# A change to a kernel

A Trainium2 kernel in Tile. Each change is traced through the code before it is run; then its result is given, and at the end why.

## The inputs

From the reference program:

~~~python
D_MODEL = 2048
BATCH = 1
SEQ = 256
DEPTH = 2
CHUNK = 64
EPS = 1e-6
N_EVEN = (DEPTH + 1) // 2
N_ODD = DEPTH // 2
GMLP_BLOCK = 128
A_HEADS = 8
A_HEAD_DIM = D_MODEL // 2 // A_HEADS
D_A = A_HEADS * A_HEAD_DIM
POOL_WINDOWS = (2, 4, 8, 16)
B_GROUPS = len(POOL_WINDOWS)
B_GROUP_DIM = D_MODEL // 2 // B_GROUPS
D_B = B_GROUPS * B_GROUP_DIM
C_HEADS = 16
Q_LORA = 512
KV_LORA = 512
NOPE_DIM = 128
ROPE_DIM = 64
V_DIM = 128
ROPE_THETA = 10000.0
Q_BLOCK = 128
D_FF = -(-8 * D_MODEL // (3 * 256)) * 256
kernel_name = "hybrid_gmlp_pool_mla_stream_trunk"
_drawn_inputs = setup_inputs
def setup_inputs(seed: int = 0) -> dict:
    key = jax.random.key(seed)
    ks = jax.random.split(key, 24)
    f32 = jnp.float32
    def w(k, shape, fan_in):
        return jax.random.normal(k, shape, f32) * (fan_in ** -0.5)
    def gain(k, shape):
        return 1.0 + 0.05 * jax.random.normal(k, shape, f32)
    return {
        'x': jax.random.normal(ks[0], (BATCH, SEQ, D_MODEL), f32),
        'g_mix': gain(ks[1], (DEPTH, D_MODEL)),
        'g_ffn': gain(ks[2], (DEPTH, D_MODEL)),
        'g_final': gain(ks[3], (D_MODEL,)),
        'w_in_ab': w(ks[4], (N_EVEN, D_MODEL, 2 * D_A + D_B), D_MODEL),
        'g_v': gain(ks[5], (N_EVEN, D_A)),
        'w_s': w(ks[6], (N_EVEN, A_HEADS, GMLP_BLOCK, GMLP_BLOCK), GMLP_BLOCK),
        'b_s': 1.0 + 0.1 * jax.random.normal(ks[7], (N_EVEN, A_HEADS, GMLP_BLOCK), f32),
        'w_pool': w(ks[8], (N_EVEN, B_GROUPS, B_GROUP_DIM, B_GROUP_DIM), B_GROUP_DIM),
        'pool_scale': 1.0 + 0.1 * jax.random.normal(ks[9], (N_EVEN, D_B), f32),
        'w_out_ab': w(ks[10], (N_EVEN, D_A + D_B, D_MODEL), D_A + D_B),
        'w_in_c': w(ks[11], (N_ODD, D_MODEL, Q_LORA + KV_LORA + ROPE_DIM), D_MODEL),
        'g_cq': gain(ks[12], (N_ODD, Q_LORA)),
        'g_ckv': gain(ks[13], (N_ODD, KV_LORA)),
        'w_uq': w(ks[14], (N_ODD, Q_LORA, C_HEADS * (NOPE_DIM + ROPE_DIM)), Q_LORA),
        'w_ukv': w(ks[15], (N_ODD, KV_LORA, C_HEADS * (NOPE_DIM + V_DIM)), KV_LORA),
        'w_out_c': w(ks[16], (N_ODD, C_HEADS * V_DIM, D_MODEL), C_HEADS * V_DIM),
        'w_gate': w(ks[17], (DEPTH, D_MODEL, D_FF), D_MODEL),
        'w_up': w(ks[18], (DEPTH, D_MODEL, D_FF), D_MODEL),
        'w_down': w(ks[19], (DEPTH, D_FF, D_MODEL), D_FF),
    }
def setup_inputs(seed=0):
    import zlib
    import numpy as np
    out = dict(_drawn_inputs(seed))
    spreads = {}
    factors = {'g_v': 3.106, 'g_cq': 8.0, 'g_ckv': 6.845}
    for name, (base, spread) in spreads.items():
        noise = np.random.default_rng([zlib.crc32(name.encode()), seed]).standard_normal(out[name].shape)
        drawn = base * np.exp(spread * noise) if base else spread * noise
        out[name] = __import__('jax').numpy.asarray(drawn.astype(out[name].dtype))
    for name, factor in factors.items():
        out[name] = (out[name] * factor).astype(out[name].dtype)
    return out
~~~

## The kernel

This version passes the check below. Parts that the changes do not touch are left out, as marked.

~~~python
from contextlib import ExitStack
import concourse.bass as bass
import concourse.tile as tile
from concourse import mybir
from concourse._compat import with_exitstack
from concourse.masks import make_identity
F32 = mybir.dt.float32
F32R = mybir.dt.float32r
AF = mybir.ActivationFunctionType
ALU = mybir.AluOpType
AX = mybir.AxisListType
P = 128
D = 2048
T = 256
KD = D // P
DFF = 5632
NF = DFF // P
PARTS = (4, 4, 3)
SEVEN = (3, 5, 7)
AHEAD = 2
EPS = 1e-6
NH = 16
SM = (128 + 64) ** -0.5
WIN = (2, 4, 8, 16)
SPLIT = 1024
@with_exitstack
def trunk(ctx: ExitStack, tc: tile.TileContext, a: dict, out: bass.AP):
    nc = tc.nc
    pool = lambda name, bufs, **kw: ctx.enter_context(tc.tile_pool(name=name, bufs=bufs, **kw))
    const = pool("const", 1)
    big = pool("big", 1)
    raws = pool("raws", 3)
    whs = pool("whs", 6)
# ... lines 34 to 36 left out
    ps_mm = pool("ps_mm", 4, space=bass.MemoryType.PSUM)
    ps_sm = pool("ps_sm", 4, space=bass.MemoryType.PSUM)
    def stage(**bufs):
        st = ExitStack()
        return st, *(st.enter_context(tc.tile_pool(name=n, bufs=b)) for n, b in bufs.items())
    def ev(shape, dtype=F32):
        return evs.tile([P, *shape], dtype, name="ev")
    x = big.tile([P, 2, D], F32, name="x")
    xs = big.tile([P, KD, 2 * T], F32R, name="xs")
    pending = []
    gains = const.tile([P, a["gains"].shape[1]], F32, name="gains")
    nc.scalar.dma_start(out=gains, in_=a["gains"])
    rope_c = const.tile([P, T], F32, name="rope_c")
    rope_s = const.tile([P, T], F32, name="rope_s")
    cnt = const.tile([P, 16], F32, name="cnt")
    g_at = {}
    at = 0
# ... lines 54 to 56 left out
    def gain(name, i):
        return gains[:, g_at[name] + i:g_at[name] + i + 1]
    ones = const.tile([P, P], F32, name="ones")
    nc.vector.memset(ones, 1.0)
    ident = const.tile([P, P], F32, name="ident")
    make_identity(nc, ident)
    mhalf = const.tile([P, 2], F32, name="mhalf")
    nc.vector.memset(mhalf, -0.5)
    half = const.tile([P, 2], F32, name="half")
    nc.vector.memset(half, 0.5)
    warm = const.tile([P, 1], F32, name="warm")
    nc.scalar.activation(out=warm, in_=ones[:, 0:1], func=AF.Gelu_apprx_tanh)
    ps = ps_sm.tile([P, 512], F32, name="sm")
    for _ in range(10):
        nc.tensor.matmul(ps[:, :P], lhsT=ones, rhs=ones, start=True, stop=True)
    def split_weights(src, n):
        raw = raws.tile([P, 2 * SPLIT], F32, name="raw")
        nc.sync.dma_start(out=raw[:, :n], in_=src)
        return split_raw(raw, n)
    def split_raw(raw, n, step=SPLIT):
        parts = []
        for o in range(0, n, step):
            m = min(step, n - o)
            wh = whs.tile([P, SPLIT], F32R, name="wh")
            wl = wls.tile([P, SPLIT], F32R, name="wl")
            nc.scalar.activation(out=wh[:, :m], in_=raw[:, o:o + m], func=AF.Copy)
            nc.vector.tensor_tensor(out=wl[:, :m], in0=raw[:, o:o + m], in1=wh[:, :m].bitcast(F32), op=ALU.subtract)
            parts.append((wh, wl, m))
        return parts
    def column(w, nk, moving):
        ps = ps_mm.tile([P, 2 * T], F32, name="mm")
        k = 0
        for o in range(0, nk * P, 2 * SPLIT):
            n = min(2 * SPLIT, nk * P - o)
            for wh, wl, m in split_weights(w[:, o:o + n], n):
                for j in range(m // P):
                    product(ps, wh[:, j * P:(j + 1) * P], wl[:, j * P:(j + 1) * P], moving[:, k, :], k == 0, k == nk - 1)
                    k += 1
                    if k % 4 == 0:
                        next_pending()
        return ps
    def next_pending(n=1):
        for _ in range(min(n, len(pending))):
            pending.pop(0)()
    def product(ps, wh, wl, mv, first, last):
        if last and not first:
            nc.tensor.matmul(ps[:, :T], lhsT=wl, rhs=mv[:, :T], start=False, stop=False)
            nc.tensor.matmul(ps, lhsT=wh, rhs=mv, start=False, stop=True)
        else:
            nc.tensor.matmul(ps, lhsT=wh, rhs=mv, start=first, stop=False)
            nc.tensor.matmul(ps[:, :T], lhsT=wl, rhs=mv[:, :T], start=False, stop=last)
    def short_product(ps, wh, wl, mv, first, last):
        nc.tensor.matmul(ps[:, :T], lhsT=wh, rhs=mv[:, :T], start=first, stop=False)
        nc.tensor.matmul(ps[:, :T], lhsT=wh, rhs=mv[:, T:], start=False, stop=False)
        nc.tensor.matmul(ps[:, :T], lhsT=wl, rhs=mv[:, :T], start=False, stop=last)
    def columns(w, nk, nm, moving):
        per = (2 * SPLIT) // (nk * P)
        for m0 in range(0, nm, per):
            n = min(per, nm - m0)
            parts = split_weights(w[:, m0 * nk * P:(m0 + n) * nk * P], n * nk * P)
            for i in range(n):
                ps = ps_mm.tile([P, 2 * T], F32, name="mm")
# ... lines 119 to 124 left out
    def gather_halves(ps):
        c = ev([T])
        nc.scalar.activation(out=c, in_=ps[:, T:], func=AF.Copy)
        s = ev([T])
        nc.vector.tensor_tensor(out=s, in0=ps[:, :T], in1=c, op=ALU.add)
        return s
    def split_into(dst, src, scale=None):
        if scale is None:
            nc.scalar.activation(out=dst[:, :T], in_=src, func=AF.Copy)
            nc.vector.tensor_tensor(out=dst[:, T:], in0=src, in1=dst[:, :T].bitcast(F32), op=ALU.subtract)
        else:
            nc.scalar.activation(out=dst[:, :T], in_=src, func=AF.Copy, scale=scale)
            nc.vector.scalar_tensor_tensor(out=dst[:, T:], in0=src, scalar=scale, in1=dst[:, :T].bitcast(F32),
                                           op0=ALU.mult, op1=ALU.subtract)
    def add_square(acc, src, first):
        if first:
            nc.scalar.activation(out=acc, in_=src, func=AF.Square)
        else:
            sq = ev([T])
            nc.scalar.activation(out=sq, in_=src, func=AF.Square)
            nc.vector.tensor_tensor(out=acc, in0=acc, in1=sq, op=ALU.add)
    def rstd_of(accs, n):
        ps = ps_sm.tile([P, 512], F32, name="sm")
        for t in range(2):
            for i, acc in enumerate(accs):
                nc.tensor.matmul(ps[:, t:t + 1], lhsT=acc[:, t * P:(t + 1) * P], rhs=ones[:, 0:1], start=i == 0, stop=i == len(accs) - 1)
        v = stat.tile([P, 2], F32, name="rstd_v")
        nc.vector.tensor_scalar(out=v, in0=ps[:, :2], scalar1=1.0 / n, scalar2=EPS, op0=ALU.mult, op1=ALU.add)
        tok = stat.tile([P, 2], F32, name="rtok")
        nc.gpsimd.tensor_tensor(out=tok, in0=v, in1=mhalf, op=ALU.pow)
        return tok
    def spread(tok):
        ps = ps_sm.tile([P, 512], F32, name="sm")
        for t in range(2):
            nc.tensor.matmul(ps[:, t * P:(t + 1) * P], lhsT=tok[:, t:t + 1].broadcast_to([P, P]), rhs=ident, start=True, stop=True)
        return ps[:, :T]
    def kept(ps, scale=1.0):
        r = stat.tile([P, T], F32, name="rstd")
        nc.scalar.activation(out=r, in_=ps, func=AF.Copy, scale=scale)
        return r
    def token_product(ps, hi, lo, wh, wl, first, last):
        nc.tensor.matmul(ps, lhsT=hi, rhs=wh, start=first, stop=False)
        nc.tensor.matmul(ps, lhsT=hi, rhs=wl, start=False, stop=False)
        nc.tensor.matmul(ps, lhsT=lo, rhs=wh, start=False, stop=last)
    def block(parts, i):
        wh, wl, _ = parts[i // 2]
        s = slice(i % 2 * 512, i % 2 * 512 + 512)
        return wh[:, s], wl[:, s]
    def token_halves(nk, moving, evict, chunks):
        held = []
        for t in range(2):
            ps = ps_mm.tile([P, 512], F32, name="mm")
            for k in range(nk):
                if t == 0 and k % 4 == 0:
                    held.append(next(chunks))
                hi = moving[:, k, t * P:(t + 1) * P]
                lo = moving[:, k, T + t * P:T + (t + 1) * P]
                token_product(ps, hi, lo, *block(held[k // 4], k % 4), k == 0, k == nk - 1)
            evict(t, ps)
    def token_major(w, k0, nk, blocks, moving, evict, chunks=None):
        for c in blocks:
            pss = [ps_mm.tile([P, 512], F32, name="mm") for _ in range(2)]
            for i in range(0, nk, 4):
                if chunks is None:
                    parts = split_weights(w[c, :, (k0 + i) * 512:(k0 + i + 4) * 512], 2048)
                else:
                    parts = next(chunks)
                for k in range(i, i + 4):
                    wh, wl = block(parts, k - i)
                    for t in range(2):
                        hi = moving[:, k, t * P:(t + 1) * P]
                        lo = moving[:, k, T + t * P:T + (t + 1) * P]
                        token_product(pss[t], hi, lo, wh, wl, k == 0, k == nk - 1)
                next_pending(2)
            evict(c, pss)
    def turned(src, put):
        pt = ps_sm.tile([P, 512], F32, name="sm")
        for j in range(2):
            for t in range(2):
                o = j * T + t * P
                nc.tensor.transpose(pt[:, o:o + P], src(t, j), ident)
        put(pt)
    def into_trunk(w, k0, nk, moving, g, sums, chunks=None, scaled=None):
        def turn(m, src):
            def put(pt):
                for j in range(2):
                    split_into(xs[:, m + j, :], pt[:, j * T:(j + 1) * T], gain(g, m + j))
            def put_pair(pt):
                xg = ev([2, T])
                for j in range(2):
                    nc.scalar.activation(out=xg[:, j, :], in_=pt[:, j * T:(j + 1) * T], func=AF.Copy, scale=gain(g, m + j))
                seven = m // 2 in SEVEN
                if seven:
                    a11, a21, a12, a22 = xg[:, 0, :P], xg[:, 0, P:], xg[:, 1, :P], xg[:, 1, P:]
                    f = ev([3, P])
                    s1, s2, s4 = (f[:, i, :] for i in range(3))
                    nc.vector.tensor_tensor(out=s1, in0=a21, in1=a22, op=ALU.add)
                    nc.vector.tensor_tensor(out=s2, in0=s1, in1=a11, op=ALU.subtract)
                    nc.vector.tensor_tensor(out=a21, in0=a11, in1=a21, op=ALU.subtract)
                    nc.vector.tensor_tensor(out=s4, in0=a12, in1=s2, op=ALU.subtract)
                nc.scalar.activation(out=xs[:, m:m + 2, :T], in_=xg, func=AF.Copy)
                nc.vector.tensor_tensor(out=xs[:, m:m + 2, T:], in0=xg, in1=xs[:, m:m + 2, :T].bitcast(F32), op=ALU.subtract)
                if not seven:
                    return
                q = scaled["forms"][:, SEVEN.index(m // 2), :, :, :]
                nc.scalar.activation(out=q[:, 0, :, :], in_=f, func=AF.Copy)
                nc.vector.tensor_tensor(out=q[:, 1, :, :], in0=f, in1=q[:, 0, :, :].bitcast(F32), op=ALU.subtract)
            turned(src, put_pair if scaled else put)
        def turn_scaled(c):
            xn = []
            def two(m):
                for t in range(2 if m == 0 else 0):
                    e = ev([512])
                    nc.scalar.activation(out=e, in_=x[:, t, c * 512:(c + 1) * 512], func=AF.Copy, scale=scaled["by"][:, t:t + 1])
                    xn.append(e)
                turn(4 * c + m, lambda t, j: xn[t][:, (m + j) * P:(m + j + 1) * P])
            pending.extend([lambda: two(0), lambda: two(2)])
        def evict(c, pss):
            s = slice(c * 512, (c + 1) * 512)
            for t in range(2):
                nc.vector.tensor_tensor(out=x[:, t, s], in0=pss[t], in1=x[:, t, s], op=ALU.add)
            if g is None:
                return
            for t in range(2):
                sq = ev([512])
                nc.scalar.activation(out=sq, in_=x[:, t, s], func=AF.Square, accum_out=sums[:, t, c:c + 1])
            if g == "final":
                for t in range(2):
                    nc.vector.tensor_tensor(out=x[:, t, s], in0=x[:, t, s], in1=gfin[:, s], op=ALU.mult)
            elif scaled is None:
                for m in (4 * c, 4 * c + 2):
                    pending.append(lambda m=m: turn(m, lambda t, j: x[:, t, (m + j) * P:(m + j + 1) * P]))
            elif c == 2:
                scaled["by"], scaled["back"] = trunk_rstd(sums[:, :, :3], 1536, back=True)
                for b in range(3):
                    turn_scaled(b)
            elif c == 3:
                turn_scaled(3)
        if g != "final":
            token_major(w, k0, nk, range(4), moving, evict, chunks)
            return
        def finish(t, ps):
            s = slice(1536, 2048)
            y = x[:, t, s]
            nc.vector.tensor_tensor(out=y, in0=ps, in1=y, op=ALU.add)
            sq = ev([512])
            nc.scalar.activation(out=sq, in_=y, func=AF.Square, accum_out=sums[:, t, 3:4])
            v = stat.tile([P, 1], F32, name="rstd_s")
            nc.vector.tensor_reduce(out=v, in_=sums[:, t, :], axis=AX.X, op=ALU.add)
            nc.vector.tensor_scalar(out=v, in0=v, scalar1=1.0 / D, scalar2=EPS, op0=ALU.mult, op1=ALU.add)
            r = stat.tile([P, 1], F32, name="rtok")
            nc.gpsimd.tensor_tensor(out=r, in0=v, in1=mhalf[:, 0:1], op=ALU.pow)
            for c in (0, 2, 1, 3):
                z = x[:, t, c * 512:(c + 1) * 512]
                if c < 2:
                    nc.scalar.activation(out=z, in_=z, func=AF.Copy, scale=r)
                elif c == 2:
                    nc.vector.tensor_scalar(out=z, in0=z, scalar1=r, scalar2=None, op0=ALU.mult)
                else:
                    nc.vector.scalar_tensor_tensor(out=z, in0=z, scalar=r, in1=gfin[:, s], op0=ALU.mult, op1=ALU.mult)
                nc.sync.dma_start(out=out[:, t, c * 512:(c + 1) * 512], in_=z)
        token_major(w, k0, nk, range(3), moving, evict, chunks)
        token_halves(nk, moving, finish, chunks)
    def trunk_rstd(sums, n=D, back=False):
        v = stat.tile([P, 2], F32, name="rstd_s")
        nc.vector.tensor_reduce(out=v, in_=sums, axis=AX.X, op=ALU.add)
        nc.vector.tensor_scalar(out=v, in0=v, scalar1=1.0 / n, scalar2=EPS, op0=ALU.mult, op1=ALU.add)
        tok = stat.tile([P, 2], F32, name="rtok")
        nc.gpsimd.tensor_tensor(out=tok, in0=v, in1=mhalf, op=ALU.pow)
        if not back:
            return tok
        inv = stat.tile([P, 2], F32, name="rback")
        nc.gpsimd.tensor_tensor(out=inv, in0=v, in1=half, op=ALU.pow)
        return tok, inv
    def hidden():
        return big.tile([P, KD, 2 * T], F32R, name="hid")
    def forms():
        return big.tile([P, len(SEVEN), 2, 3, P], F32R, name="ckv")
    gfin = None
    def token_sums():
        return stat.tile([P, 2, 4], F32, name="tsum")
    vg = big.tile([P, 2, 1024], F32, name="ckv")
    vss = stat.tile([P, 2, 2], F32, name="vss")
    sums = big.tile([P, 8 + KD, T], F32, name="hid")
    acc, sq, xin = sums[:, :4, :], sums[:, 4:8, :], sums[:, 8:, :]
    pss = [[ps_mm.tile([P, 512], F32, name="mm") for t in range(2)] for c in range(2)]
    for k0 in range(0, KD, 2):
        raw = raws.tile([P, 2 * SPLIT], F32, name="raw")
        if k0 == 0:
            for k in range(2):
                nc.sync.dma_start(out=xin[:, k, :], in_=a["x"][:, k, :])
                for c in range(2 * k, 2 * k + 2):
                    nc.sync.dma_start(out=raw[:, c * 512:(c + 1) * 512], in_=a["w_v0"][0][:, c * 512:(c + 1) * 512])
        else:
            nc.sync.dma_start(out=xin[:, k0:k0 + 2, :], in_=a["x"][:, k0:k0 + 2, :])
            nc.sync.dma_start(out=raw, in_=a["w_v0"][k0 // 2])
        step = SPLIT if k0 else 512
        for k in (k0, k0 + 1):
            split_into(xs[:, k, :], xin[:, k, :], gain("mix0", k))
            parts = split_raw(raw[:, (k - k0) * 1024:(k - k0 + 1) * 1024], 1024, step)
            for c in range(2):
                wh, wl, _ = parts[c * 512 // step]
                s = slice(c * 512 % step, c * 512 % step + 512)
                for t in range(2):
                    hi = xs[:, k, t * P:(t + 1) * P]
                    lo = xs[:, k, T + t * P:T + (t + 1) * P]
                    nc.tensor.matmul(pss[c][t], lhsT=hi, rhs=wh[:, s], start=k == 0, stop=False)
# ... lines 332 to 355 left out
    vv = stat.tile([P, 2], F32, name="vv")
    nc.vector.tensor_tensor(out=vv, in0=vss[:, :, 0], in1=vss[:, :, 1], op=ALU.add)
    nc.vector.tensor_scalar(out=vv, in0=vv, scalar1=1.0 / 1024, scalar2=EPS, op0=ALU.mult, op1=ALU.add)
    vr = stat.tile([P, 2], F32, name="vr")
# ... lines 360 to 362 left out
    PAD = 16
    st, att, qpool = stage(att=1, qpool=2)
    pa = att.tile([P, 2, PAD + T], F32, name="pa")
    pb = att.tile([P, 2, PAD + T], F32, name="pb")
# ... lines 367 to 369 left out
    diff = big.tile([P, 4, 2 * T], F32R, name="sums")
    def pool_group(g, z):
# ... lines 372 to 376 left out
        d = att.tile([P, 2, T], F32, name="dd")
        nc.vector.scalar_tensor_tensor(out=d, in0=cur[:, :, PAD:], scalar=1.0 / win, in1=z[:, :, PAD:], op0=ALU.mult, op1=ALU.subtract)
        h = stat.tile([P, 2, 16], F32, name="head")
# ... lines 380 to 383 left out
    def pool_product(g):
        parts = split_weights(a["w_pool"][:, g * 512:(g + 1) * 512], 512)
        wh, wl, _ = parts[0]
        for i in range(2):
            ps = ps_mm.tile([P, 2 * T], F32, name="mm")
            for k in range(2):
                s = slice((i * 2 + k) * P, (i * 2 + k + 1) * P)
                short_product(ps, wh[:, s], wl[:, s], diff[:, 2 * (g % 2) + k, :], k == 0, k == 1)
            m = 2 * g + i
            split_into(ab[:, 8 + m, :], ps[:, :T], gain("pool", m))
    for g in range(4):
        z = qpool.tile([P, 2, PAD + T], F32, name="qn")
# ... lines 396 to 405 left out
    for m in range(8):
# ... lines 407 to 409 left out
        ps = column(a["w_u0"][m], KD, xs)
# ... lines 411 to 416 left out
        mix = ps_sm.tile([P, 512], F32, name="sm")
# ... lines 418 to 425 left out
    st.close()
    sums, scaled = token_sums(), {"forms": forms()}
    into_trunk(a["w_o0"], 0, KD, ab, "ffn0", sums, scaled=scaled)
    def quad_seven(raw):
        sums = big.tile([P, 2048], F32, name="sums")
        sub = lambda out, p, q: nc.vector.tensor_tensor(out=out, in0=p, in1=q, op=ALU.subtract)
        b = [raw[:, i * 512:(i + 1) * 512] for i in range(4)]
        t1, t3, t2, t4 = (sums[:, i * 512:(i + 1) * 512] for i in range(4))
        sub(sums[:, :1024], raw[:, 512:1536], raw[:, :1024])
        parts = split_raw(raw[:, 1024:], 1024)
        nc.vector.tensor_tensor(out=t2, in0=t3, in1=b[0], op=ALU.add)
        sub(t4, b[3], t2)
        parts += split_raw(sums[:, 1024:], 1024)
        parts += split_raw(raw[:, :512], 512)
        parts += split_raw(sums[:, :1024], 1024)
        return dict(zip(("b22", "b21", "t2", "t4", "b11", "", "t1", "t3"), (block(parts, i) for i in range(8))))
    def quad_eight(raw):
        parts = split_raw(raw, 2048)
        return dict(zip(("b11", "b12", "b22", "b21"), (block(parts, i) for i in range(4))))
    def chunks_of(layer):
        wgu, wd = a[f"w_gu{layer}"], a[f"w_d{layer}"]
        todo = []
        at = 0
        for n in PARTS:
            for c in range(at, at + n):
                for j in range(KD // 2):
                    todo.append((wgu[c, j], quad_seven if j in SEVEN else quad_eight))
            for c in range(4):
                for i in range(0, 4 * n, 4):
                    todo.append((wd[c, :, (4 * at + i) * 512:(4 * at + i + 4) * 512], lambda raw: split_raw(raw, 2048)))
            at += n
        ready = []
        for n in range(len(todo)):
            while len(ready) <= AHEAD and todo:
                src, split = todo.pop(0)
                raw = raws.tile([P, 2 * SPLIT], F32, name="raw")
                nc.sync.dma_start(out=raw, in_=src)
                ready.append(split(raw))
            yield ready.pop(0)
    def feed_forward(layer, sums, scaled, g_next):
        chunks = chunks_of(layer)
        forms = scaled["forms"]
        f = None
        after = token_sums()
        at = 0
        st, hds = stage(hds=2)
        copy = lambda ps: (e := ev([512]), nc.scalar.activation(out=e, in_=ps, func=AF.Copy))[0]
        add = lambda out, p, q: nc.vector.tensor_tensor(out=out, in0=p, in1=q, op=ALU.add)
        for part, n in enumerate(PARTS):
            hid = hidden()
            for c in range(n):
                c11, c12, c21, c22 = (ps_mm.tile([P, 512], F32, name="mm") for _ in range(4))
                open_ = set()
                def sum_into(ps, left, right, last):
                    token_product(ps, *left, *right, id(ps) not in open_, last)
                    open_.add(id(ps))
                for j in range(KD // 2):
                    w = next(chunks)
                    lasting = j == KD // 2 - 1
                    x11, x21, x12, x22 = ((xs[:, k, t * P:(t + 1) * P], xs[:, k, T + t * P:T + (t + 1) * P])
                                          for k in (2 * j, 2 * j + 1) for t in range(2))
                    if j not in SEVEN:
                        for xk, bg, bu in (((x11, x21), "b11", "b12"), ((x12, x22), "b21", "b22")):
                            for x_t, pg, pu in ((xk[0], c11, c12), (xk[1], c21, c22)):
                                sum_into(pg, x_t, w[bg], False)
                                sum_into(pu, x_t, w[bu], pu is c22 and xk[0] is x12 and j == max(set(range(KD // 2)) - set(SEVEN)))
                    else:
                        if j == SEVEN[0]:
                            p1, p6, p5, p7 = (ps_sm.tile([P, 512], F32, name="sm") for _ in range(4))
                        q = forms[:, SEVEN.index(j)]
                        s1, s2, s4 = ((q[:, 0, i, :], q[:, 1, i, :]) for i in range(3))
                        sum_into(c11, x12, w["b21"], lasting)
                        sum_into(c12, s4, w["b22"], lasting)
                        sum_into(c21, x22, w["t4"], lasting)
                        sum_into(p1, x11, w["b11"], lasting)
                        sum_into(p6, s2, w["t2"], lasting)
                        sum_into(p5, s1, w["t1"], lasting)
                        sum_into(p7, x21, w["t3"], lasting)
                    if j in (1, 2):
                        next_pending(2)
                    if j == KD // 2 - 2:
                        e22 = copy(c22)
                if f is None:
                    f = stat.tile([P, 2], F32, name="factor")
                    nc.vector.tensor_tensor(out=f, in0=trunk_rstd(sums), in1=scaled["back"], op=ALU.mult)
                e11, e12, e21, u2 = copy(c11), copy(c12), copy(c21), copy(p6)
                u4 = ev([512])
                add(e11, p1, e11)
                add(u2, p1, u2)
                add(u4, p5, u2)
                add(u2, p7, u2)
                add(e21, u2, e21)
                add(u2, p5, u2)
                add(e12, u4, e12)
                add(e22, u2, e22)
                hd = []
                for t, (g, u) in enumerate(((e11, e12), (e21, e22))):
                    nc.scalar.activation(out=g, in_=g, func=AF.Silu, scale=f[:, t:t + 1])
                    h = hds.tile([P, 512], F32, name="hd")
                    nc.vector.scalar_tensor_tensor(out=h, in0=u, scalar=f[:, t:t + 1], in1=g, op0=ALU.mult, op1=ALU.mult)
                    hd.append(h)
                for m in (0, 2):
                    def put(pt, hid=hid, m=4 * c + m):
                        pair = hid[:, m:m + 2, :]
                        src = pt.rearrange("p (j t) -> p j t", j=2)
                        nc.scalar.activation(out=pair[:, :, :T], in_=src, func=AF.Copy)
                        nc.vector.tensor_tensor(out=pair[:, :, T:], in0=src, in1=pair[:, :, :T].bitcast(F32), op=ALU.subtract)
                    pending.append(lambda m=m, hd=hd, put=put: turned(lambda t, j: hd[t][:, (m + j) * P:(m + j + 1) * P], put))
            final = part == len(PARTS) - 1
            if final and g_next == "final":
                nonlocal gfin
                gfin = big.tile([P, D], F32, name="sums")
                nc.scalar.dma_start(out=gfin, in_=a["g_final"].broadcast_to([P, D]))
            into_trunk(None, 0, 4 * n, hid, g_next if final else None, after, chunks)
            at += n
        st.close()
        return after
    sums = feed_forward(0, sums, scaled, "mix1")
    def rotated(s):
        y = ev([T])
        for f, t in ((slice(0, 64), slice(64, 128)), (slice(64, 128), slice(0, 64))):
            nc.vector.tensor_tensor(out=y[t], in0=s[f], in1=rope_s[f], op=ALU.mult)
        u = ev([T])
        nc.vector.tensor_tensor(out=u, in0=s, in1=rope_c, op=ALU.mult)
        return u, y
    os_ = hidden()
    cq = big.tile([P, 4, 2 * T], F32R, name="sums")
    ckv = big.tile([P, 4, 2 * T], F32R, name="ckv")
    st, att, qpool = stage(att=1, qpool=2)
    kz = att.tile([P, 2, T], F32, name="dd")
    nc.vector.memset(kz, 0.0)
    acc_kv = att.tile([P, T], F32, name="pa")
    rx = None
    for m in range(4):
        ps = column(a["w_ckv"][m], KD, xs)
# ... lines 561 to 576 left out
    acc_q = att.tile([P, T], F32, name="pb")
    for m in range(4):
        ps = column(a["w_cq"][m], KD, xs)
# ... lines 580 to 587 left out
    kv = big.tile([P, 2 * NH * T], F32, name="xs")
    kn = kv[:, :NH * T].rearrange("p (h t) -> p h t", h=NH)
    vt = kv[:, NH * T:].rearrange("p (t c) -> p t c", t=2)
    for m, ps in columns(a["w_kn"], 4, NH, ckv):
# ... lines 592 to 594 left out
        if m == 3:
            rqs = kept(spread(tok), SM)
    def evict_v1(c, pss):
        for t in range(2):
            nc.scalar.activation(out=vt[:, t, c * 512:(c + 1) * 512], in_=pss[t], func=AF.Copy, scale=rkv_tok[:, t:t + 1])
    token_major(a["w_v1"], 0, 4, range(4), ckv, evict_v1)
    def scores(h, qn, qr):
        ps = ps_sm.tile([P, 512], F32, name="sm")
# ... lines 603 to 609 left out
        mx = stat.tile([P, 2], F32, name="mx")
        nc.vector.tensor_reduce(out=mx[:, 0:1], in_=ps[:, 0:P], axis=AX.X, op=ALU.max, negate=True)
        nc.vector.tensor_reduce(out=mx[:, 1:2], in_=ps[:, P:P + T], axis=AX.X, op=ALU.max, negate=True)
        pr = att.tile([P, 384], F32, name=("pa", "pb")[h % 2])
        sm = stat.tile([P, 2], F32, name="sm")
        nc.scalar.activation(out=pr[:, 0:P], in_=ps[:, 0:P], func=AF.Exp, bias=mx[:, 0:1], accum_out=sm[:, 0:1])
        nc.scalar.activation(out=pr[:, P:384], in_=ps[:, P:384], func=AF.Exp, bias=mx[:, 1:2], accum_out=sm[:, 1:2])
        rs = stat.tile([P, 2], F32, name="rsum")
# ... lines 618 to 621 left out
    def transposed(pr):
        pt = ps_sm.tile([P, 512], F32, name="sm")
        for i in range(3):
            nc.tensor.transpose(pt[:, i * P:(i + 1) * P], pr[:, i * P:(i + 1) * P], ident)
        prt = ev([384])
        nc.scalar.activation(out=prt, in_=pt[:, :384], func=AF.Copy)
        return prt
    def values(h, prt):
        o = ps_sm.tile([P, 512], F32, name="sm")
        nc.tensor.matmul(o[:, :T], lhsT=vt[:, 0, h * P:(h + 1) * P], rhs=prt[:, 0:T], start=True, stop=False)
        nc.tensor.matmul(o[:, P:T], lhsT=vt[:, 1, h * P:(h + 1) * P], rhs=prt[:, T:384], start=False, stop=True)
        split_into(os_[:, h, :], o[:, :T])
    q_tiles = columns(a["w_q"], 4, 24, cq)
    queries, probs = {}, {}
    for p in range(10):
        if p < 8:
            qn = qpool.tile([P, 2, T], F32, name="qn")
            qr = qpool.tile([P, T], F32, name="qr")
# ... lines 640 to 658 left out
    sums, scaled = token_sums(), {"forms": forms()}
    xs = big.tile([P, KD, 2 * T], F32R, name="xs")
    into_trunk(a["w_o1"], 0, KD, os_, "ffn1", sums, scaled=scaled)
    feed_forward(1, sums, scaled, "final")
GAINS = [("mix0", 16), ("mix1", 16), ("ffn0", 16), ("ffn1", 16), ("v", 8), ("pool", 8), ("cq", 4), ("ckv", 4)]
def _laid_out(i):
    import numpy as np
    def tiles(w):
        k, m = w.shape
        return np.ascontiguousarray(w.reshape(k // P, P, m // P, P).transpose(2, 1, 0, 3))
    def rows(w):
        return np.ascontiguousarray(tiles(w).transpose(1, 0, 2, 3).reshape(P, -1))
    def wide(w):
        k, m = w.shape
        return np.ascontiguousarray(w.reshape(k // P, P, m // 512, 512).transpose(2, 1, 0, 3).reshape(m // 512, P, -1))
    def flat(t):
        return t.reshape(t.shape[0], P, -1)
    def gain(v):
        return v.reshape(-1, P).T
    o = {}
    o["x"] = np.ascontiguousarray(i["x"][0].T.reshape(KD, P, T).transpose(1, 0, 2))
    parts = {"mix0": i["g_mix"][0], "mix1": i["g_mix"][1], "ffn0": i["g_ffn"][0], "ffn1": i["g_ffn"][1],
             "v": i["g_v"][0], "pool": i["pool_scale"][0], "cq": i["g_cq"][0], "ckv": i["g_ckv"][0]}
# ... lines 682 to 693 left out
    o["w_kr"] = flat(tiles(np.concatenate([w[:, 1024:1056]] * 2 + [w[:, 1056:]] * 2, axis=1)))[0]
    w = i["w_uq"][0].reshape(512, NH, 192)
    cols = []
    for p in range(8):
        cols += [w[:, 2 * p, :128], w[:, 2 * p + 1, :128], *(w[:, h, f:f + 32] for f in (128, 160) for h in (2 * p, 2 * p + 1))]
    o["w_q"] = rows(np.concatenate(cols, axis=1))
    w = i["w_ukv"][0].reshape(512, NH, 256)
    o["w_kn"] = rows(w[:, :, :128].reshape(512, -1))
    o["w_v1"] = wide(w[:, :, 128:].reshape(512, -1))
    o["w_o1"] = wide(i["w_out_c"][0])
    for l in range(2):
        g, u = (i[n][l].reshape(KD // 2, 2, P, DFF // 512, 512) for n in ("w_gate", "w_up"))
        o[f"w_gu{l}"] = np.ascontiguousarray(np.stack([g[:, 0], u[:, 0], u[:, 1], g[:, 1]]).transpose(3, 1, 2, 0, 4)).reshape(DFF // 512, KD // 2, P, -1)
        o[f"w_d{l}"] = wide(i["w_down"][l])
    t = np.arange(T, dtype=np.float32)
    inv = np.float32(10000.0) ** (-np.arange(0, 64, 2, dtype=np.float32) / np.float32(64))
    ang = (t[:, None] * inv[None, :]).astype(np.float32).T
    o["rope_c"] = np.ascontiguousarray(np.tile(np.cos(ang), (4, 1)))
    o["rope_s"] = np.ascontiguousarray(np.concatenate([np.sin(ang)] * 2 + [-np.sin(ang)] * 2))
    o["cnt"] = np.ascontiguousarray(np.broadcast_to(1.0 / np.arange(1, 17, dtype=np.float32), (P, 16)))
    return o
def kernel(**inputs):
    import numpy as np
    import concourse.bacc as bacc
    from concourse.bass_utils import run_bass_kernel_spmd
    laid = _laid_out({k: np.asarray(v) for k, v in inputs.items()})
    nc = bacc.Bacc("TRN2", target_bir_lowering=False, num_devices=1)
    arrays, args = {}, {}
    for name, v in laid.items():
        arrays[f"in_{name}"] = v
        args[name] = nc.dram_tensor(f"in_{name}", v.shape, mybir.dt.from_np(v.dtype), kind="ExternalInput").ap()
    out = nc.dram_tensor("out_0", (P, 2, D), F32, kind="ExternalOutput").ap()
# ... lines 726 to 731 left out
~~~

## The check

Each version is built for the chip and then run in the instruction-level simulator with its race detector on. The run must end, and the outputs must be finite and agree with the reference within bounds. A version can fail by a data race, a semaphore race, a deadlock, NaN or inf, wrong values, a read of memory that it has not written, or a refusal by the build. The simulator fills memory that was never written with NaN and refuses most reads of bytes that still belong to an earlier tile. Tile gives a tile its slot at its first write; tiles of one tag take their slots in the order in which the code first writes them, while other ready work may be reordered; a deadlock over slots is found when the kernel is built. The race detector takes semaphore waits and drains, with what follows from them, as order. Queue order serves between TensorE's matmuls and transposes, except in the row-tile case below; on another engine it does not order a compute instruction's write after an earlier compute instruction's read, whatever the distance. It also counts as data races, when nothing orders them, two engines on one PSUM bank and 32-partition quadrant, reads included; two matmuls from different row tiles of one tiling mode into one bank and quadrant; and two Pool instructions in which different Q7 cores both read or both write the same 16 partitions, the cores being counted from each operand's start partition. A wait on an engine's compute instruction covers its earlier compute instructions. Most reads of SBUF or PSUM bytes last written under another tensor's name are refused, padding included.

## Change 1, to the kernel above

~~~diff
--- before.py
+++ after.py
@@ -17,6 +17,7 @@
 NF = DFF // P
 PARTS = (4, 4, 3)
 SEVEN = (3, 5, 7)
+SEVEN_DOWN = {4: (3, 5), 3: (3,)}
 AHEAD = 2
 EPS = 1e-6
 NH = 16
@@ -197,6 +198,8 @@
                         token_product(pss[t], hi, lo, wh, wl, k == 0, k == nk - 1)
                 next_pending(2)
             evict(c, pss)
+    copy = lambda ps: (e := ev([512]), nc.scalar.activation(out=e, in_=ps, func=AF.Copy))[0]
+    add = lambda out, p, q: nc.vector.tensor_tensor(out=out, in0=p, in1=q, op=ALU.add)
     def turned(src, put):
         pt = ps_sm.tile([P, 512], F32, name="sm")
         for j in range(2):
@@ -204,7 +207,22 @@
                 o = j * T + t * P
                 nc.tensor.transpose(pt[:, o:o + P], src(t, j), ident)
         put(pt)
-    def into_trunk(w, k0, nk, moving, g, sums, chunks=None, scaled=None):
+    def split_pair(dst, src, q=None):
+        if q is not None:
+            a11, a21, a12, a22 = src[:, 0, :P], src[:, 0, P:], src[:, 1, :P], src[:, 1, P:]
+            f = ev([q.shape[2], P])
+            s1, s2, s4 = (f[:, i, :] for i in range(3))
+            s3 = f[:, 3, :] if q.shape[2] == 4 else a21
+            nc.vector.tensor_tensor(out=s1, in0=a21, in1=a22, op=ALU.add)
+            nc.vector.tensor_tensor(out=s2, in0=s1, in1=a11, op=ALU.subtract)
+            nc.vector.tensor_tensor(out=s3, in0=a11, in1=a21, op=ALU.subtract)
+            nc.vector.tensor_tensor(out=s4, in0=a12, in1=s2, op=ALU.subtract)
+        nc.scalar.activation(out=dst[:, :, :T], in_=src, func=AF.Copy)
+        nc.vector.tensor_tensor(out=dst[:, :, T:], in0=src, in1=dst[:, :, :T].bitcast(F32), op=ALU.subtract)
+        if q is not None:
+            nc.scalar.activation(out=q[:, 0], in_=f, func=AF.Copy)
+            nc.vector.tensor_tensor(out=q[:, 1], in0=f, in1=q[:, 0].bitcast(F32), op=ALU.subtract)
+    def into_trunk(w, k0, nk, moving, g, sums, chunks=None, scaled=None, pairs=None, pair_into=None):
         def turn(m, src):
             def put(pt):
                 for j in range(2):
@@ -213,22 +231,7 @@
                 xg = ev([2, T])
                 for j in range(2):
                     nc.scalar.activation(out=xg[:, j, :], in_=pt[:, j * T:(j + 1) * T], func=AF.Copy, scale=gain(g, m + j))
-                seven = m // 2 in SEVEN
-                if seven:
-                    a11, a21, a12, a22 = xg[:, 0, :P], xg[:, 0, P:], xg[:, 1, :P], xg[:, 1, P:]
-                    f = ev([3, P])
-                    s1, s2, s4 = (f[:, i, :] for i in range(3))
-                    nc.vector.tensor_tensor(out=s1, in0=a21, in1=a22, op=ALU.add)
-                    nc.vector.tensor_tensor(out=s2, in0=s1, in1=a11, op=ALU.subtract)
-                    nc.vector.tensor_tensor(out=a21, in0=a11, in1=a21, op=ALU.subtract)
-                    nc.vector.tensor_tensor(out=s4, in0=a12, in1=s2, op=ALU.subtract)
-                nc.scalar.activation(out=xs[:, m:m + 2, :T], in_=xg, func=AF.Copy)
-                nc.vector.tensor_tensor(out=xs[:, m:m + 2, T:], in0=xg, in1=xs[:, m:m + 2, :T].bitcast(F32), op=ALU.subtract)
-                if not seven:
-                    return
-                q = scaled["forms"][:, SEVEN.index(m // 2), :, :, :]
-                nc.scalar.activation(out=q[:, 0, :, :], in_=f, func=AF.Copy)
-                nc.vector.tensor_tensor(out=q[:, 1, :, :], in0=f, in1=q[:, 0, :, :].bitcast(F32), op=ALU.subtract)
+                split_pair(xs[:, m:m + 2, :], xg, scaled["forms"][:, SEVEN.index(m // 2)] if m // 2 in SEVEN else None)
             turned(src, put_pair if scaled else put)
         def turn_scaled(c):
             xn = []
@@ -242,7 +245,7 @@
         def evict(c, pss):
             s = slice(c * 512, (c + 1) * 512)
             for t in range(2):
-                nc.vector.tensor_tensor(out=x[:, t, s], in0=pss[t], in1=x[:, t, s], op=ALU.add)
+                add(x[:, t, s], pss[t], x[:, t, s])
             if g is None:
                 return
             for t in range(2):
@@ -260,8 +263,12 @@
                     turn_scaled(b)
             elif c == 3:
                 turn_scaled(3)
+        if pairs is not None:
+            for b in pairs:
+                pair_into(2 * b, evict)
+        blocks = range(4) if pairs is None else range(2 * len(pairs), 4)
         if g != "final":
-            token_major(w, k0, nk, range(4), moving, evict, chunks)
+            token_major(w, k0, nk, blocks, moving, evict, chunks)
             return
         def finish(t, ps):
             s = slice(1536, 2048)
@@ -283,7 +290,7 @@
                 else:
                     nc.vector.scalar_tensor_tensor(out=z, in0=z, scalar=r, in1=gfin[:, s], op0=ALU.mult, op1=ALU.mult)
                 nc.sync.dma_start(out=out[:, t, c * 512:(c + 1) * 512], in_=z)
-        token_major(w, k0, nk, range(3), moving, evict, chunks)
+        token_major(w, k0, nk, blocks[:-1], moving, evict, chunks)
         token_halves(nk, moving, finish, chunks)
     def trunk_rstd(sums, n=D, back=False):
         v = stat.tile([P, 2], F32, name="rstd_s")
@@ -310,11 +317,12 @@
     pss = [[ps_mm.tile([P, 512], F32, name="mm") for t in range(2)] for c in range(2)]
     for k0 in range(0, KD, 2):
         raw = raws.tile([P, 2 * SPLIT], F32, name="raw")
-        if k0 == 0:
+        if k0 <= 2:
+            n = 512 if k0 == 0 else 1024
             for k in range(2):
-                nc.sync.dma_start(out=xin[:, k, :], in_=a["x"][:, k, :])
-                for c in range(2 * k, 2 * k + 2):
-                    nc.sync.dma_start(out=raw[:, c * 512:(c + 1) * 512], in_=a["w_v0"][0][:, c * 512:(c + 1) * 512])
+                nc.sync.dma_start(out=xin[:, k0 + k, :], in_=a["x"][:, k0 + k, :])
+                for o in range(k * 1024, (k + 1) * 1024, n):
+                    nc.sync.dma_start(out=raw[:, o:o + n], in_=a["w_v0"][k0 // 2][:, o:o + n])
         else:
             nc.sync.dma_start(out=xin[:, k0:k0 + 2, :], in_=a["x"][:, k0:k0 + 2, :])
             nc.sync.dma_start(out=raw, in_=a["w_v0"][k0 // 2])
@@ -435,24 +443,27 @@
         parts = split_raw(raw[:, 1024:], 1024)
         nc.vector.tensor_tensor(out=t2, in0=t3, in1=b[0], op=ALU.add)
         sub(t4, b[3], t2)
-        parts += split_raw(sums[:, 1024:], 1024)
         parts += split_raw(raw[:, :512], 512)
         parts += split_raw(sums[:, :1024], 1024)
-        return dict(zip(("b22", "b21", "t2", "t4", "b11", "", "t1", "t3"), (block(parts, i) for i in range(8))))
+        parts += split_raw(sums[:, 1024:], 1024)
+        return dict(zip(("b22", "b21", "b11", "", "t1", "t3", "t2", "t4"), (block(parts, i) for i in range(8))))
     def quad_eight(raw):
         parts = split_raw(raw, 2048)
         return dict(zip(("b11", "b12", "b22", "b21"), (block(parts, i) for i in range(4))))
     def chunks_of(layer):
-        wgu, wd = a[f"w_gu{layer}"], a[f"w_d{layer}"]
+        wgu, wd, we = (a[f"{n}{layer}"] for n in ("w_gu", "w_d", "w_e"))
+        quad = lambda j, seven: quad_seven if j in seven else quad_eight
+        whole = lambda raw: split_raw(raw, 2 * SPLIT)
         todo = []
         at = 0
         for n in PARTS:
             for c in range(at, at + n):
-                for j in range(KD // 2):
-                    todo.append((wgu[c, j], quad_seven if j in SEVEN else quad_eight))
-            for c in range(4):
-                for i in range(0, 4 * n, 4):
-                    todo.append((wd[c, :, (4 * at + i) * 512:(4 * at + i + 4) * 512], lambda raw: split_raw(raw, 2048)))
+                todo += [(wgu[c, j], quad(j, SEVEN)) for j in range(KD // 2)]
+            last = at + n == sum(PARTS)
+            for b in range(1 if last else 2):
+                todo += [(wd[b, 2 * at + j], quad(j, SEVEN_DOWN[n])) for j in range(2 * n)]
+            if last:
+                todo += [(we[c, :, i * 512:(i + 4) * 512], whole) for c in range(2) for i in range(0, 4 * n, 4)]
             at += n
         ready = []
         for n in range(len(todo)):
@@ -462,53 +473,64 @@
                 nc.sync.dma_start(out=raw, in_=src)
                 ready.append(split(raw))
             yield ready.pop(0)
+    def quads(n, seven, left, forms, chunks, between):
+        cs = [ps_mm.tile([P, 512], F32, name="mm") for _ in range(4)]
+        c11, c12, c21, c22 = cs
+        ps = None
+        open_ = set()
+        def sum_into(ps, l, r, last):
+            token_product(ps, *l, *r, id(ps) not in open_, last)
+            open_.add(id(ps))
+        for j in range(n):
+            w = next(chunks)
+            lasting = j == n - 1
+            x11, x21, x12, x22 = ((left[:, k, t * P:(t + 1) * P], left[:, k, T + t * P:T + (t + 1) * P])
+                                  for k in (2 * j, 2 * j + 1) for t in range(2))
+            if j in seven:
+                if j == seven[0]:
+                    ps = [ps_sm.tile([P, 512], F32, name="sm") for _ in range(4)]
+                p1, p6, p5, p7 = ps
+                q = forms[:, seven.index(j)]
+                s1, s2, s4, *s3 = ((q[:, 0, i, :], q[:, 1, i, :]) for i in range(q.shape[2]))
+                sum_into(c11, x12, w["b21"], lasting)
+                sum_into(c12, s4, w["b22"], lasting)
+                for p, l, r in ((p1, x11, "b11"), (p5, s1, "t1"), (p7, s3[0] if s3 else x21, "t3"), (p6, s2, "t2")):
+                    sum_into(p, l, w[r], j == seven[-1])
+                    if p is p7:
+                        sum_into(c21, x22, w["t4"], lasting)
+            else:
+                terms = [(c, x_t, w[b]) for xk, bs in (((x11, x21), ("b11", "b12")), ((x12, x22), ("b21", "b22")))
+                         for c, x_t, b in ((c11, xk[0], bs[0]), (c12, xk[0], bs[1]), (c21, xk[1], bs[0]), (c22, xk[1], bs[1]))]
+                if lasting:
+                    terms = [terms[i + h] for i in range(4) for h in (0, 4)]
+                final = {id(c): i for i, (c, *_) in enumerate(terms)}
+                eight_last = j == max(set(range(n)) - set(seven))
+                for i, (c, l, r) in enumerate(terms):
+                    sum_into(c, l, r, i == final[id(c)] and (lasting or (c is c22 and eight_last)))
+            if j in (1, 2):
+                next_pending(2)
+            between(j, cs, ps)
+        return cs, ps
     def feed_forward(layer, sums, scaled, g_next):
         chunks = chunks_of(layer)
-        forms = scaled["forms"]
         f = None
         after = token_sums()
         at = 0
         st, hds = stage(hds=2)
-        copy = lambda ps: (e := ev([512]), nc.scalar.activation(out=e, in_=ps, func=AF.Copy))[0]
-        add = lambda out, p, q: nc.vector.tensor_tensor(out=out, in0=p, in1=q, op=ALU.add)
         for part, n in enumerate(PARTS):
             hid = hidden()
+            seven_d = SEVEN_DOWN[n]
+            final = part == len(PARTS) - 1
+            hforms = hds.tile([P, 2, 2, 3, P] if not final else [P, 1, 2, 4, P], F32R, name="hforms", bufs=1)
             for c in range(n):
-                c11, c12, c21, c22 = (ps_mm.tile([P, 512], F32, name="mm") for _ in range(4))
-                open_ = set()
-                def sum_into(ps, left, right, last):
-                    token_product(ps, *left, *right, id(ps) not in open_, last)
-                    open_.add(id(ps))
-                for j in range(KD // 2):
-                    w = next(chunks)
-                    lasting = j == KD // 2 - 1
-                    x11, x21, x12, x22 = ((xs[:, k, t * P:(t + 1) * P], xs[:, k, T + t * P:T + (t + 1) * P])
-                                          for k in (2 * j, 2 * j + 1) for t in range(2))
-                    if j not in SEVEN:
-                        for xk, bg, bu in (((x11, x21), "b11", "b12"), ((x12, x22), "b21", "b22")):
-                            for x_t, pg, pu in ((xk[0], c11, c12), (xk[1], c21, c22)):
-                                sum_into(pg, x_t, w[bg], False)
-                                sum_into(pu, x_t, w[bu], pu is c22 and xk[0] is x12 and j == max(set(range(KD // 2)) - set(SEVEN)))
-                    else:
-                        if j == SEVEN[0]:
-                            p1, p6, p5, p7 = (ps_sm.tile([P, 512], F32, name="sm") for _ in range(4))
-                        q = forms[:, SEVEN.index(j)]
-                        s1, s2, s4 = ((q[:, 0, i, :], q[:, 1, i, :]) for i in range(3))
-                        sum_into(c11, x12, w["b21"], lasting)
-                        sum_into(c12, s4, w["b22"], lasting)
-                        sum_into(c21, x22, w["t4"], lasting)
-                        sum_into(p1, x11, w["b11"], lasting)
-                        sum_into(p6, s2, w["t2"], lasting)
-                        sum_into(p5, s1, w["t1"], lasting)
-                        sum_into(p7, x21, w["t3"], lasting)
-                    if j in (1, 2):
-                        next_pending(2)
-                    if j == KD // 2 - 2:
-                        e22 = copy(c22)
+                e22 = []
+                cs, (p1, p6, p5, p7) = quads(KD // 2, SEVEN, xs, scaled["forms"], chunks,
+                                             lambda j, cs, ps: e22.append(copy(cs[3])) if j == KD // 2 - 2 else None)
                 if f is None:
                     f = stat.tile([P, 2], F32, name="factor")
                     nc.vector.tensor_tensor(out=f, in0=trunk_rstd(sums), in1=scaled["back"], op=ALU.mult)
-                e11, e12, e21, u2 = copy(c11), copy(c12), copy(c21), copy(p6)
+                e22, = e22
+                e11, e12, e21, u2 = *(copy(p) for p in cs[:3]), copy(p6)
                 u4 = ev([512])
                 add(e11, p1, e11)
                 add(u2, p1, u2)
@@ -525,18 +547,40 @@
                     nc.vector.scalar_tensor_tensor(out=h, in0=u, scalar=f[:, t:t + 1], in1=g, op0=ALU.mult, op1=ALU.mult)
                     hd.append(h)
                 for m in (0, 2):
-                    def put(pt, hid=hid, m=4 * c + m):
+                    def put(pt, hid=hid, hforms=hforms, seven_d=seven_d, m=4 * c + m):
                         pair = hid[:, m:m + 2, :]
                         src = pt.rearrange("p (j t) -> p j t", j=2)
-                        nc.scalar.activation(out=pair[:, :, :T], in_=src, func=AF.Copy)
-                        nc.vector.tensor_tensor(out=pair[:, :, T:], in0=src, in1=pair[:, :, :T].bitcast(F32), op=ALU.subtract)
+                        if m // 2 in seven_d:
+                            hg = ev([2, T])
+                            nc.scalar.activation(out=hg, in_=src, func=AF.Copy)
+                            split_pair(pair, hg, hforms[:, seven_d.index(m // 2)])
+                        else:
+                            split_pair(pair, src)
                     pending.append(lambda m=m, hd=hd, put=put: turned(lambda t, j: hd[t][:, (m + j) * P:(m + j + 1) * P], put))
-            final = part == len(PARTS) - 1
-            if final and g_next == "final":
-                nonlocal gfin
-                gfin = big.tile([P, D], F32, name="sums")
-                nc.scalar.dma_start(out=gfin, in_=a["g_final"].broadcast_to([P, D]))
-            into_trunk(None, 0, 4 * n, hid, g_next if final else None, after, chunks)
+            def pair_into(c, evict, hid=hid, hforms=hforms, seven_d=seven_d):
+                s0, s1 = slice(c * 512, (c + 1) * 512), slice((c + 1) * 512, (c + 2) * 512)
+                def between(j, cs, ps):
+                    if j != seven_d[-1]:
+                        return
+                    if final and g_next == "final":
+                        nonlocal gfin
+                        gfin = big.tile([P, D], F32, name="sums")
+                        nc.scalar.dma_start(out=gfin, in_=a["g_final"].broadcast_to([P, D]))
+                    p1, p6, p5, p7 = ps
+                    u2 = copy(p6)
+                    u4 = ev([512])
+                    add(x[:, 0, s0], p1, x[:, 0, s0])
+                    add(u2, p1, u2)
+                    add(u4, p5, u2)
+                    add(u2, p7, u2)
+                    add(x[:, 1, s0], x[:, 1, s0], u2)
+                    add(u2, p5, u2)
+                    add(x[:, 0, s1], x[:, 0, s1], u4)
+                    add(x[:, 1, s1], x[:, 1, s1], u2)
+                (c11, c12, c21, c22), _ = quads(2 * n, seven_d, hid, hforms, chunks, between)
+                evict(c, (c11, c21))
+                evict(c + 1, (c12, c22))
+            into_trunk(None, 0, 4 * n, hid, g_next if final else None, after, chunks, pairs=range(1 if final else 2), pair_into=pair_into)
             at += n
         st.close()
         return after
@@ -704,7 +748,10 @@
     for l in range(2):
         g, u = (i[n][l].reshape(KD // 2, 2, P, DFF // 512, 512) for n in ("w_gate", "w_up"))
         o[f"w_gu{l}"] = np.ascontiguousarray(np.stack([g[:, 0], u[:, 0], u[:, 1], g[:, 1]]).transpose(3, 1, 2, 0, 4)).reshape(DFF // 512, KD // 2, P, -1)
-        o[f"w_d{l}"] = wide(i["w_down"][l])
+        w = i["w_down"][l].reshape(NF // 2, 2, P, 2, 2, 512)
+        o[f"w_d{l}"] = np.ascontiguousarray(np.stack([w[:, 0, :, :, 0], w[:, 0, :, :, 1], w[:, 1, :, :, 1], w[:, 1, :, :, 0]]
+                                                     ).transpose(3, 1, 2, 0, 4)).reshape(2, NF // 2, P, -1)
+        o[f"w_e{l}"] = wide(i["w_down"][l][-PARTS[-1] * 512:, 1024:])
     t = np.arange(T, dtype=np.float32)
     inv = np.float32(10000.0) ** (-np.arange(0, 64, 2, dtype=np.float32) / np.float32(64))
     ang = (t[:, None] * inv[None, :]).astype(np.float32).T
~~~

### Trace

1. Hunks in order.
- `SEVEN_DOWN`: pair indices for the down product.
- `copy`/`add` move to `trunk` scope.
- `split_pair` gathers the splitting code; it uses `ev` tiles and a forms slice.
- `into_trunk` gains `pairs`, `pair_into` and `blocks`.
- First loop: for `k0 == 2` the loads are cut in two.
- `quad_seven`: order of split parts and names.
- `chunks_of`: new order, a new layout of `w_d` and a new array `w_e`.
- `quads`: 4 "mm" and 4 "sm" banks.
- `feed_forward`: `hforms` in `hds`, `put`, `pair_into`, and `gfin` moved later.
- Host layout of `w_d`, `w_e`.

2. First loop. At k0=2, n=1024. k=0 gives o=0 and k=1 gives o=1024, both from `a["w_v0"][1]`; xin rows 2 and 3 are loaded. k0=0 gives o=0,512 then 1024,1536, the same pieces as before. Every byte of `raw` and `xin` is written before its split.

3. Host layout. `w_down[l]` is 5632 x 2048, and 22·2·128 by 2·2·512 matches. Each stacked piece is (22,128,2,512); the stack is (4,22,128,2,512), transposed to (2,22,128,4,512), then (2,22,128,2048). The order is b11, b12, b22, b21, which `quad_eight` names. `w_e`: the last 3·512=1536 rows and columns 1024 up, so `wide` gives (2,128,6144). The last part starts at at=8, row 4096 = 5632-1536. Agreement. The printed `kernel` loop over `laid.items()` passes new names on.

4. Chunk count. Part n=4: 4·8 gate chunks, then b=0,1 with 8 each at `wd[b, 2*at + j]`; the reader makes 4 calls of `quads(8)` and two of `quads(8)` through `pair_into`. Part n=3: 24 gate chunks, 6 of b=0, then 2·3 from `we`. The reader takes 24, 6, then `token_major` over range(2,4), 3 per block. For "final", `blocks[:-1]` is range(2,3), 3 chunks, and `token_halves` takes 3. Indices reach at most 2·8+5=21. Order and count agree.

5. `quad_seven`. Parts are (b22,b21), (b11, unwritten half), (t1,t3), (t2,t4). With `parts[i // 2]` the names b22, b21, b11, "", t1, t3, t2, t4 fit. Is the unwritten half read? It is only sliced under "", and no term names "". `sums` holds t1, t3, t2, t4 at 0, 512, 1024, 1536, with all four written before their splits.

6. Algebra. t1=b12-b11, t3=b22-b12, t2=t3+b11, t4=b21-t2. `split_pair` has s1=a21+a22, s2=s1-a11, s3=a11-a21, s4=a12-s2. `between` adds p1 to (token 0, s0), p1+p6+p5 to (0, s1), p1+p6+p7 to (1, s0), and that plus p5 to (1, s1). The banks add a12·b21, s4·b22, a22·t4. These are the four right products. `evict(c, (c11, c21))` and `evict(c + 1, (c12, c22))` match token and block.

7. Does overwriting a21 hurt a later plain read? In parts with n=4 both blocks b use the same `seven_d`, so pair 3 or 5 is never read as plain. In the last part blocks 2 and 3 read hid plainly, and there `hforms` has four forms: `s3 = f[:, 3, :] if q.shape[2] == 4 else a21`. `quads` takes `s3[0]`. Closed. f of [4,P] is 512 elements, no wider than other `ev` tiles.

8. Who writes hid and `hforms` before they are read? The last gate column (c=3) leaves two pending entries for hid 12..15. Down j=1 runs `next_pending(2)`, and those rows are read at j=6,7. Pair 5 belongs to c=2 and is popped in the gate loop of c=3. Last part: hid 8..11 come at j=1 and are read at j=4,5; pair 3 (c=1) is popped during gate c=2. The defaults `hforms=hforms, seven_d=seven_d` bind the right part. All of this is written in time.

9. Accumulation flags. A bank's first product gets start=True through `open_`; the tiles stay alive in `cs` and `ps`, so ids are unique. Gate: c22 last at j=6, `eight_last` gives stop, then `between` copies it; c11, c12, c21 stop at j=7. Down n=8: lasting at j=7 is a plain pair; the reordered terms put each bank's two products together, and `final` marks the second. p banks stop at j=5. Down n=6: p starts and stops at j=3, the banks at j=5. Each group owns a whole 2 KiB bank, so one `first_mm` cannot clear another's bits, as the Trainium skill's PSUM page requires.

10. PSUM slots: can "sm" wedge? Pending turns use "sm" at j=1,2 only; the four p tiles come at j=3 and are read in `between` or after the gate. No turn is asked for between. "mm": four per `quads`, freed by `evict` before the next four. In `token_major` two per block. No cycle.

11. `gfin` shares tag "sums" (one slot). It is created at down j=3 of the last part. `next(chunks)` at j=3 has already split chunks 3, 4 and 5; only 3 is `quad_seven`, so no later tile of that tag is asked for. `nonlocal gfin` reaches `trunk`'s variable, since `feed_forward` no longer binds it. `evict(0)` multiplies after that. Closed.

12. Space. `hforms` is 2·2·3·128·4 = 6144 bytes; with `hd` 2·2048 the stage needs 10240. The att/qpool stage, which opens when this one is closed, holds at least pa 2176, pb 2176, dd 2048, qn 2·2176, qr 2·1024 = 12800. It lies over the same permanent pools, so the peak does not rise. The last `hforms` shape is 4096, under the tag's maximum. Whether `tile` takes `bufs=1` is builder behaviour that no printed line contradicts.

13. Split slots. A seven chunk still takes 4 wh and 4 wl; the product order b21, b22, b11, t1, t3, t4, t2 now follows the split order, so slots free in order. The size of `wls` is left out. In `put`, hg and f hold two `ev` slots and wait on nothing later.

14. Engines and ordering. `split_pair` runs on ScalarE and VectorE over SBUF, or reads one PSUM bank in the plain case; `add` has one PSUM input at most, within the rule that a VectorE instruction takes at most one tensor from PSUM. Tile places waits between two engines' accesses to the same bank of one tile. The mix1 turns overwrite `xs` only after the gate products, as tile dependencies order. `e22, = e22` follows the lambda's last use.

15. Rounding. Seven-product pairs in the down step add cancellation at fp32 level with hi/lo splits; 2 of 8 or 1 of 6 pairs, like the 3 of 8 in the gate. A small increase is expected.

16. Nothing found fails. The riskiest new access is the plain read of hid pair 3 in the last part, closed by `s3 = f[:, 3, :] if q.shape[2] == 4 else a21`. A pass is forecast, with remaining doubt on slots whose counts are left out.

Verdict before the run: it passes the check (chance of passing: 85 in 100).

### Result

The version passed the check. It also gave the right result on a Trainium2 chip.

## Why change 1 passed

A near version deadlocked:

~~~text
DeadlockException: Deadlock detected!
Tile sums_15647 (needed by I-15648, InstTensorTensor from kernel.py::438) is waiting for a slot of tag 'sums' (without tag= or offset=, a tile's tag is its name) of pool 'big' (bufs=1); all of that tag's slots are held by sums_15605.
Tile raw_15785 (needed by I-15786, InstDMACopy from kernel.py::472) is waiting for a slot of tag 'raw' (without tag= or offset=, a tile's tag is its name) of pool 'raws' (bufs=3); all of that tag's slots are held by raw_15645, raw_15705, raw_15739.
If the tiles on a line above must be live at the same time, raise bufs= for their tag or give some of them another tag.
  line 771, in kernel: with tile.TileContext(nc) as tc:
~~~

From that version to this one (the hunks that bear on the fault; 4 others are left out):

~~~diff
--- before.py
+++ after.py
@@ -555,9 +558,4 @@
                             split_pair(pair, src)
                     pending.append(lambda m=m, hd=hd, put=put: turned(lambda t, j: hd[t][:, (m + j) * P:(m + j + 1) * P], put))
-            final = part == len(PARTS) - 1
-            if final and g_next == "final":
-                nonlocal gfin
-                gfin = big.tile([P, D], F32, name="sums")
-                nc.scalar.dma_start(out=gfin, in_=a["g_final"].broadcast_to([P, D]))
             def pair_into(c, evict, hid=hid, hforms=hforms, seven_d=seven_d):
                 s0, s1 = slice(c * 512, (c + 1) * 512), slice((c + 1) * 512, (c + 2) * 512)
@@ -565,4 +563,8 @@
                     if j != seven_d[-1]:
                         return
+                    if final and g_next == "final":
+                        nonlocal gfin
+                        gfin = big.tile([P, D], F32, name="sums")
+                        nc.scalar.dma_start(out=gfin, in_=a["g_final"].broadcast_to([P, D]))
                     p1, p6, p5, p7 = ps
                     u2 = copy(p6)
~~~

The easiest place to break was `gfin`, which shares the one slot of tag "sums" with the scratch tile of `quad_seven` and stays live until `finish` has used it. In the last part of layer 1, pair 3 of the down product is also split by `quad_seven`. With `AHEAD = 2`, that chunk is split in the `next(chunks)` call of down j=1.

The near version wrote `gfin` before `into_trunk`, when only down chunks 0 and 1 had been split. The message fits. Likely `sums_15605` is `gfin`, and `sums_15647` is the scratch tile of chunk 3, whose first subtract waits for the slot. `gfin` is released only after evictions that need chunk 3. Likely `raw_15645` is that chunk's raw tile, with the next two chunks in the other slots, so `raw_15785` waits as well.

Here `gfin` is made inside `between`, past `if j != seven_d[-1]`, so at j=3. Chunks 3, 4 and 5 are then already split, 4 and 5 use `quad_eight`, and the `we` chunks use `whole`. No later tile takes "sums". `evict(c, (c11, c21))`, the first reader of `gfin`, comes afterwards. The rule is slot assignment in order of first write, with one slot; it comes from the check's description, and the message confirms it.

The trace in hindsight. Step 11 decided it: it counted the chunks already split at j=3 and found no later user of the tag.

Step 12 is false at "= 12800": it mixes two stages. The first, from printed tiles, is 2176 + 2176 + 2048 + 4352 = 10752 bytes; the later one is 1536 + 1536 + 2048 + 4096 + 2048 = 11264. Both still exceed 10240.

Step 10 is false at "Pending turns use "sm" at j=1,2 only": `token_major` also calls `next_pending(2)`, though with no p tiles open. Its "freed by `evict`" holds for the down product only: the "mm" banks of a gate `quads` are freed by `copy`.

Step 12 guessed at `bufs=1` on `tile`, and step 13 left the size of `wls` open; the pass settles both, and the rounding of step 15 within the bounds.

To carry over. When a long-lived tile shares a one-slot tag with scratch that a look-ahead generator writes, count which chunks have been split at the long-lived tile's first write, and check that no later chunk asks for that tag before its last read.
